# A change to a kernel

A Trainium2 kernel in Tile. Each change is traced through the code before it is run; then its result is given, and at the end why.

## The inputs

From the reference program:

~~~python
D_MODEL = 1024
BATCH = 1
SEQ = 1024
DEPTH = 1
N_META = 16
BLOCK = 128
LEAD_PAD = BLOCK - N_META
SB_HEAD_DIM = 64
SB_WIDTH = D_MODEL // 2
SB_HEADS = SB_WIDTH // SB_HEAD_DIM
HG_HEAD_DIM = 128
HG_WIDTH = D_MODEL - SB_WIDTH
HG_HEADS = HG_WIDTH // HG_HEAD_DIM
MIX_WIDTH = SB_WIDTH + HG_WIDTH
IN_SPLITS = [SB_WIDTH, SB_WIDTH, SB_WIDTH, HG_WIDTH, HG_WIDTH, HG_WIDTH, HG_WIDTH]
IN_PROJ_WIDTH = sum(IN_SPLITS)
N_GROUPS = 4
EXPERTS_PER_GROUP = 8
N_EXPERTS = N_GROUPS * EXPERTS_PER_GROUP
TOP_K_IN_GROUP = 2
EXPERT_FF = D_MODEL // 2
MOE_BLOCK = 128
EPS = 1e-6
kernel_name = 'hymba_stickbreak_hgrn2_hier_moe'
_drawn_inputs = setup_inputs
def setup_inputs(seed: int = 0) -> dict:
    key = jax.random.key(seed)
    ks = jax.random.split(key, 18)
    f32 = jnp.float32
    def nrm(k, shape, scale):
        return jax.random.normal(k, shape, f32) * scale
    return {
        'x': nrm(ks[0], (BATCH, SEQ, D_MODEL), 1.0),
        'meta_tokens': nrm(ks[1], (N_META, D_MODEL), 1.0),
        'lb_logits': nrm(ks[2], (DEPTH + 1, HG_WIDTH), 0.1).at[-1].add(2.0),
        'g_mix': 1.0 + nrm(ks[3], (DEPTH, D_MODEL), 0.02),
        'w_in': nrm(ks[4], (DEPTH, D_MODEL, IN_PROJ_WIDTH), D_MODEL ** -0.5),
        'sb_gain': 1.0 + nrm(ks[5], (DEPTH, SB_WIDTH), 0.02),
        'hg_gain': 1.0 + nrm(ks[6], (DEPTH, HG_WIDTH), 0.02),
        'w_out': nrm(ks[7], (DEPTH, MIX_WIDTH, D_MODEL), MIX_WIDTH ** -0.5),
        'g_ffn': 1.0 + nrm(ks[8], (DEPTH, D_MODEL), 0.02),
        'w_router_group': nrm(ks[9], (DEPTH, D_MODEL, N_GROUPS), D_MODEL ** -0.5),
        'b_router_group': nrm(ks[10], (DEPTH, N_GROUPS), 0.01),
        'w_router_expert': nrm(ks[11], (DEPTH, D_MODEL, N_EXPERTS), D_MODEL ** -0.5),
        'b_router_expert': nrm(ks[12], (DEPTH, N_EXPERTS), 0.01),
        'w_expert_gate': nrm(ks[13], (DEPTH, N_EXPERTS, D_MODEL, EXPERT_FF), D_MODEL ** -0.5),
        'w_expert_up': nrm(ks[14], (DEPTH, N_EXPERTS, D_MODEL, EXPERT_FF), D_MODEL ** -0.5),
        'w_expert_down': nrm(ks[15], (DEPTH, N_EXPERTS, EXPERT_FF, D_MODEL), EXPERT_FF ** -0.5),
        'g_final': 1.0 + nrm(ks[16], (D_MODEL,), 0.02),
    }
def setup_inputs(seed=0):
    import zlib
    import numpy as np
    out = dict(_drawn_inputs(seed))
    spreads = {}
    factors = {'hg_gain': 2.984,
     'b_router_group': 12.435,
     'b_router_expert': 13.881,
     'g_final': 8.188,
     'sb_gain': 3.586,
     'g_ffn': 2.886}
    for name, (base, spread) in spreads.items():
        noise = np.random.default_rng([zlib.crc32(name.encode()), seed]).standard_normal(out[name].shape)
        drawn = base * np.exp(spread * noise) if base else spread * noise
        out[name] = __import__('jax').numpy.asarray(drawn.astype(out[name].dtype))
    for name, factor in factors.items():
        out[name] = (out[name] * factor).astype(out[name].dtype)
    return out
~~~

## The kernel

This version passes the check below. Parts that the changes do not touch are left out, as marked.

~~~python
from contextlib import ExitStack
import concourse.bass as bass
import concourse.tile as tile
from concourse import mybir
from concourse._compat import with_exitstack
F32 = mybir.dt.float32
F32R = mybir.dt.float32r
BF16 = mybir.dt.bfloat16
I32 = mybir.dt.int32
U32 = mybir.dt.uint32
AF = mybir.ActivationFunctionType
ALU = mybir.AluOpType
AX = mybir.AxisListType
PSUM = bass.MemoryType.PSUM
DRAM = bass.MemoryType.DRAM
P = 128
T = 1024
M = 16
W = M + T
NT = T // P
D = 1024
KD = D // P
EPS = 1e-6
def bcast(ap, n):
    return bass.AP(tensor=ap.tensor, offset=ap.offset, ap=[[0, P], [1, n]])
# ... lines 26 to 47 left out
):
# ... lines 49 to 52 left out
    def pool(name, bufs, side="left", **kw):
        return tc.tile_pool(name=name, bufs=bufs, side=side, reuse_waits="tile", **kw)
    const = ctx.enter_context(pool("const", 1))
    dram = ctx.enter_context(tc.tile_pool(name="dram", bufs=1, space=DRAM))
    psum = ctx.enter_context(tc.tile_pool(name="psum", bufs=2, space=PSUM))
    def after(first, then):
        tc.add_manual_dep(then.ins, first.ins.name, mybir.DependencyInfo(mybir.DependencyClass.Sync, mybir.DependencyReason.DATA), reason="pace")
    def bank(tag):
        return psum.tile([P, 512], F32, name=tag, tag=tag)
    def bank4(tag):
        return bank(tag).rearrange("p (a b) -> p a b", b=P)
    ones = const.tile([P, P], F32, name="ones")
    nc.vector.memset(ones, 1.0)
    ident = const.tile([P, P], F32, name="ident")
    nc.gpsimd.affine_select(ident, ones, pattern=[[1, P]], compare_op=ALU.is_equal, fill=0.0,
                            base=0, channel_multiplier=-1)
    small = const.tile([P, 18], F32, name="small")
# ... lines 70 to 72 left out
    nc.scalar.activation(small[:, 17:18], zero, AF.Sigmoid)
    def mixed_rows(i, n):
        return mixed[i // 4].rearrange("(u p) d -> p u d", p=P)[:, i % 4:i % 4 + n, :]
    def rstd_of(pl, ss, n, count, tag, eng=nc.vector):
        np_ = ss.shape[0]
        v = pl.tile([P, 2, n], F32, name=tag, tag=tag)
        eng.tensor_scalar(v[:np_, 0, :], ss, 1.0 / count, EPS, op0=ALU.mult, op1=ALU.add)
        nc.gpsimd.tensor_tensor(v[:np_, 1, :], v[:np_, 0, :], mhalf[:np_, :n], op=ALU.pow)
        return v[:, 1, :]
    NE, NG, EG, C = 32, 4, 8, 112
    rt = ctx.enter_context(pool("rt", 1))
    iota = rt.tile([P, P], F32, name="iota")
    nc.gpsimd.iota(iota, pattern=[[1, P]], base=0, channel_multiplier=0, allow_small_or_imprecise_dtypes=True)
    tokb = rt.tile([P, NT], F32, name="tokb")
    nc.gpsimd.iota(tokb, pattern=[[P, NT]], base=-T, channel_multiplier=1, allow_small_or_imprecise_dtypes=True)
    eid = rt.tile([P, NT, 2], F32, name="eid")
    rank = rt.tile([P, NT, 2], F32, name="rank")
    gate = rt.tile([P, NT, 2], F32, name="gate")
    tab = rt.tile([P, 2, NE], F32, name="tab")
    idx = rt.tile([P, NE], I32, name="idx")
    cnt = rt.tile([P, NE], F32, name="cnt")
    mixed = [dram.tile([4 * P, D], F32, name=f"mixed{i}") for i in range(2)]
    mrows = dram.tile([T, D], F32, name="mrows")
    a_ctx, m_ctx, h_ctx, w_ctx = ExitStack(), ExitStack(), ExitStack(), ExitStack()
    apool = a_ctx.enter_context(pool("apool", 1, side="right"))
    aH = apool.tile([P, KD, W], F32R, name="aH")
    aL = apool.tile([P, KD, W], F32R, name="aL")
    mc = m_ctx.enter_context(pool("mc", 1))
    FULL = [(0, 346), (346, 348), (694, 346)]
    START = [(0, 272), (272, 384), (656, 384)]
    REAL = [(M, 512), (M + 512, 512)]
# ... lines 104 to 107 left out
    gm = att.tile([P, NT + 1, P], F32, name="gm", tag="av", bufs=1).rearrange("p a b -> p (a b)")[:, :D]
    def load_rows(i):
        n = M if i < 0 else P
        xt = att.tile([P, W], F32, name="xt", tag="beta", bufs=4)[:n, :D]
        nc.sync.dma_start(xt, meta_tokens if i < 0 else x2[P * i:P * i + P])
        return xt
    def norm_rows(i, xt):
        n = M if i < 0 else P
        c0 = 0 if i < 0 else M + P * i
        ss = att.tile([P, 1], F32, name="xss")[:n]
        xn = att.tile([P, W], F32, name="xn", tag=("kh", "kl")[i % 2])[:n, :D]
# ... lines 119 to 121 left out
        for h in range(2):
            pt = bank4("tr")
            for k in range(4):
                nc.tensor.transpose(pt[:, k, :n], xn[:, (4 * h + k) * P:(4 * h + k + 1) * P], ident[:n, :n])
            hi = aH[:, 4 * h:4 * h + 4, c0:c0 + n]
            nc.scalar.activation(hi, pt[:, :, :n], AF.Copy)
            done = nc.vector.tensor_sub(aL[:, 4 * h:4 * h + 4, c0:c0 + n], pt[:, :, :n], hi.bitcast(F32))
        return done
    def merge(*streams, until=None):
        live = list(streams)
        while live:
            st = min(live, key=lambda q: q[0])
            try:
                ns = next(st[1])
                st[0] = max(q[0] for q in live) + 1e-3 if ns is None else st[0] + ns / st[2]
            except StopIteration:
                live.remove(st)
                if st is until:
                    return
# ... lines 141 to 144 left out
    def load_block():
        col = next(blocks, None)
        if col is not None:
            raws.append((col, wp.tile([P, KD, P], F32, name="wraw")))
            nc.sync.dma_start(raws[-1][1], w_in_k[:, :, col:col + P])
    def split_block(eng=nc.vector):
        if raws:
            col, raw = raws.pop(0)
            hi = wp.tile([P, KD, P], F32R, name="whi")
            nc.scalar.activation(hi, raw, AF.Copy)
            lo = wp.tile([P, KD, P], F32R, name="wlo")
            eng.tensor_tensor(lo, raw, hi.bitcast(F32), op=ALU.subtract)
            halves.append((col, hi, lo))
    def project_chunk(hi, lo, c0, n, evac, at=None):
        ps = bank("pj")
        for k in range(KD):
            nc.tensor.matmul(ps[:, :n], lhsT=hi[:, k], rhs=aH[:, k, c0:c0 + n], start=k == 0, stop=False)
            nc.tensor.matmul(ps[:, :n], lhsT=hi[:, k], rhs=aL[:, k, c0:c0 + n], start=False, stop=False)
            nc.tensor.matmul(ps[:, :n], lhsT=lo[:, k], rhs=aH[:, k, c0:c0 + n], start=False, stop=k == KD - 1)
            if k == KD // 2 - 1:
                if at is not None:
                    at()
                yield 12 * 0.42 * n
        evac(c0, n, ps[:, :n])
        yield 12 * 0.42 * n
    def project(col, chunks, evac):
        got, hi, lo = halves.pop(0)
        assert got == col
        load_block()
        for ci, (c0, n) in enumerate(chunks):
            yield from project_chunk(hi, lo, c0, n, evac, split_block if ci == 1 else None)
    def to_tokens(stage_t, dst, first, last):
        slots = list(range(first, last))
        while slots:
            grp, slots = slots[:4], slots[4:]
# ... lines 180 to 185 left out
            if grp[0] == 0:
                nc.scalar.activation(dst[:M, 0, :], pt[:M, 0, :], AF.Copy)
                nc.scalar.activation(dst[:, 1:len(grp), :], pt[:, 1:len(grp), :], AF.Copy)
            else:
                nc.scalar.activation(dst[:, grp[0]:grp[-1] + 1, :], pt[:, :len(grp), :], AF.Copy)
    sbg = mc.tile([P, 512], F32, name="sbg")
    hgg = mc.tile([P, 512], F32, name="hgg")
    def pair_tiles():
        QS = [att.tile([P, T], F32R, name=f"qs{h}", tag="qs") for h in range(2)]
        KH = [att.tile([P, W], F32R, name=f"kh{h}", tag="kh") for h in range(2)]
        KL = [att.tile([P, W], F32R, name=f"kl{h}", tag="kl") for h in range(2)]
        V = att.tile([P, NT + 1, P], F32, name="av", bufs=1)
        return QS, KH, KL, V
    def pair_project(pr, QS, KH, KL, V, between):
        vs = stg.tile([P, NT + 1, P], F32, name="stg").rearrange("p a b -> p (a b)")
        def ev_v(c0, n, ps):
            nc.scalar.activation(vs[:, c0:c0 + n], ps, AF.Copy)
        def ev_k(c0, n, ps):
            for h in range(2):
                a, b = slice(64 * h, 64 * h + 64), slice(64 - 64 * h, 128 - 64 * h)
                c = slice(c0, c0 + n)
                nc.scalar.activation(KH[h][a, c], ps[a], AF.Copy)
                nc.vector.tensor_sub(KL[h][a, c], ps[a], KH[h][a, c].bitcast(F32))
                nc.scalar.activation(KH[h][b, c], ps[a], AF.Copy)
                nc.vector.tensor_copy(KL[h][b, c], KL[h][a, c].bitcast(F32))
        def ev_q(c0, n, ps):
            c = slice(c0 - M, c0 - M + n)
            for h in range(2):
                a, b = slice(64 * h, 64 * h + 64), slice(64 - 64 * h, 128 - 64 * h)
                nc.scalar.activation(QS[h][a, c], ps[a], AF.Copy)
                nc.vector.tensor_sub(QS[h][b, c], ps[a], QS[h][a, c].bitcast(F32))
        yield from project(512 + P * pr, FULL, ev_k)
# ... lines 218 to 224 left out
    def pair_attend(pr, QS, KH, KL, V, groups=(4, 4), stored=None):
        beta = {}
        def weights(i, h):
            S = M + P * (i + 1)
            nch = -(-S // 512)
            cut = [(c * S // nch) // 2 * 2 for c in range(nch)] + [S]
            bt = beta[i, h] = att.tile([P, W], F32, name="beta", bufs=4)
            keep = att.tile([P, W + 1], F32, name="keep", bufs=2)
            q = QS[h][:, P * i:P * i + P]
            for a, b in zip(cut[:-1], cut[1:]):
                z = bank("z")
                n = max(b - a, 256)
                nc.tensor.matmul(z[:, :n], lhsT=q, rhs=KH[h][:, a:a + n], start=True, stop=False)
                nc.tensor.matmul(z[:, :n], lhsT=q, rhs=KL[h][:, a:a + n], start=False, stop=True)
                nc.scalar.activation(bt[:, a:b], z[:, :b - a], AF.Sigmoid, scale=0.125)
                nc.scalar.activation(keep[:, a:b], z[:, :b - a], AF.Sigmoid, scale=-0.125)
            d = slice(S - P, S)
            nc.gpsimd.affine_select(bt[:, d], bt[:, d], pattern=[[-1, P]], compare_op=ALU.is_gt,
                                    fill=0.0, base=0, channel_multiplier=1)
# ... lines 244 to 250 left out
        def turn(i, h):
# ... lines 252 to 254 left out
            while slots:
                g, slots = slots[:4], slots[4:]
                pt = bank4("tr")
                t = att.tile([P, 4, P], F32, name="wT", bufs=5)
# ... lines 259 to 263 left out
                if g[0] == 0:
                    nc.vector.tensor_copy(t[:M, 0, :], pt[:M, 0, :])
                    nc.scalar.activation(t[:, 1:len(g), :], pt[:, 1:len(g), :], AF.Copy)
                elif stored is None:
                    nc.vector.tensor_copy(t[:, :len(g), :], pt[:, :len(g), :])
                else:
                    nc.scalar.activation(t[:, :len(g), :], pt[:, :len(g), :], AF.Copy)
                grp.append(t)
            return grp
        def finish(o4, i0, G):
            o8 = o4[:, :G, :].rearrange("p b (h d) -> p (b h) d", d=64)
            y = att.tile([P, 2 * G, 64], F32, name="oy", bufs=1)
            nc.scalar.activation(y, o8, AF.Square)
            ss = att.tile([P, 8], F32, name="oss")
# ... lines 278 to 289 left out
        for i in range(NT):
            end = next(e for e in ends if e > i)
            G = groups[ends.index(end)]
# ... lines 293 to 297 left out
            for h in range(2):
                wT.append(turn(i, h))
                yield 109 * (i + 2)
            for _ in pending:
                pass
            o = bank("o")
            for s in range(i + 2):
                n = M if s == 0 else P
                for h in range(2):
                    a = slice(64 * h, 64 * h + 64)
                    nc.tensor.matmul(o[a, :P], lhsT=V[:n, s, a], rhs=wT[h][s // 4][:n, s % 4, :],
                                     start=s == 0, stop=s == i + 1)
            oT = att.tile([P, P], F32, name="oT", bufs=3)
            nc.scalar.activation(oT, o[:, :P], AF.Copy)
            yield 270 * (i + 2)
            if u == 0:
# ... lines 314 to 318 left out
        if stored is None:
            tail.append(pending)
        else:
            for _ in pending:
                pass
    lbt = mc.tile([8, P], F32, name="lbt")
# ... lines 325 to 327 left out
    lbs = mc.tile([P, 4, 4], F32, name="lbs")
# ... lines 329 to 334 left out
    scT = hgp.tile([P, NT, P], F32, name="scT")
    def make_masks(last):
        for B in (1, 2, 4, 8, 16):
            n = 64 // B
            m = mc.tile([P, n, B], F32, name=f"mask{B}")
            after(last, nc.gpsimd.affine_select(m, ones[:, :64].rearrange("p (n b) -> p n b", b=B), pattern=[[-2 * B, n], [0, B]],
                                                compare_op=ALU.is_ge, fill=0.0, base=0, channel_multiplier=1))
            nc.gpsimd.affine_select(m, m, pattern=[[2 * B, n], [0, B]], compare_op=ALU.is_ge, fill=0.0,
                                    base=B - 1, channel_multiplier=-1)
            masks[B] = m.rearrange("p n b -> p (n b)").bitcast(U32)
        after(last, nc.gpsimd.memset(scT, 0.0))
    def head_tiles():
        Q2 = hgp.tile([P, NT, 192], F32, name="Q2", tag="Q2")
        F = hgp.tile([P, W], F32, name="F", tag="F")
        kR = hgp.tile([P, W], F32, name="kR")
        V = hgp.tile([P, NT + 1, P], F32, name="hv")
        return Q2, F, kR, V
    def head_project(hd, Q2, F, kR, V):
        st = stg.tile([P, NT + 1, P], F32, name="stg").rearrange("p a b -> p (a b)")
        def ev_f(c0, n, ps):
            c = slice(c0, c0 + n)
            nc.scalar.activation(F[:, c], ps, AF.Sigmoid)
            nc.scalar.activation(kR[:, c], ps, AF.Sigmoid, scale=-1.0)
            nc.gpsimd.tensor_scalar(F[:, c], F[:, c], lbc[:, hd:hd + 1], lb[:, hd:hd + 1], op0=ALU.mult, op1=ALU.add)
            nc.gpsimd.tensor_scalar(kR[:, c], kR[:, c], lbc[:, hd:hd + 1], 1.0, op0=ALU.mult, op1=ALU.mult)
        def ev_i(c0, n, ps):
            nc.scalar.activation(st[:, c0:c0 + n], ps, AF.Copy)
        def ev_q(c0, n, ps):
            s = hgp.tile([P, 520], F32, name="hsg", tag="hsg", bufs=2)[:, :512]
            nc.scalar.activation(s, ps, AF.Sigmoid)
            c = (c0 - M) // P
            nc.vector.tensor_tensor(Q2[:, c:c + 4, 0:P], ps.rearrange("p (c t) -> p c t", t=P),
                                    s.rearrange("p (c t) -> p c t", t=P), op=ALU.mult)
# ... lines 368 to 371 left out
        else:
# ... lines 373 to 395 left out
            yield from project_chunk(ih, il, *START[1], ev_i)
            last = norm_rows(7, xs.pop(7))
            make_masks(last)
            nc.sync.dma_start(sbg, bcast(sb_gain, 512))
            nc.sync.dma_start(hgg, bcast(hg_gain, 512))
# ... lines 401 to 406 left out
    def head_gate(hd, G):
        def ev_g(c0, n, ps):
            s = hgp.tile([P, 520], F32, name="hsg", tag="hsg", bufs=2)[:, :512]
            nc.scalar.activation(s, ps, AF.Sigmoid)
            nc.vector.tensor_tensor(s, ps, s, op=ALU.mult)
            c = (c0 - M) // P
            pt = bank4("tr")
            for u in range(4):
                nc.tensor.transpose(pt[:, u, :], s[:, P * u:P * u + P], ident)
            nc.vector.tensor_tensor(G[:, c:c + 4, :], pt, hgg[:, None, P * hd:P * hd + P].to_broadcast([P, 4, P]), op=ALU.mult)
        yield from project(3072 + P * hd, REAL, ev_g)
    def head_scores(qC, Q2, F, kR):
# ... lines 419 to 421 left out
        for B in (1, 2, 4, 8, 16, 32, 64):
# ... lines 423 to 459 left out
            Tn = hgp.tile([P, na], F32, name=f"T{2 * B}", **(dict(tag="hsg", bufs=2) if B == 1 else {}))
# ... lines 461 to 468 left out
    def head_out(hd, qC, Tb, kR, V, g_tile):
        KT = stg.tile([P, NT + 1, P], F32, name="stg")
# ... lines 471 to 473 left out
        Y = hgp.tile([P, NT, P], F32, name="hY", tag="F")
        for g in range(2):
            U = bank4("tr")
# ... lines 477 to 482 left out
            for u in range(4):
                c = 4 * g + u
                S2 = hgp.tile([P, P], F32, name="S", bufs=3)
# ... lines 486 to 489 left out
                S = S2
                nc.tensor.matmul(o[:, u, :], lhsT=scT[:, c, :], rhs=V[:, c + 1, :], start=True, stop=False)
                nc.tensor.matmul(o[:, u, :], lhsT=qC[:, P * c:P * c + P], rhs=S, start=False, stop=True)
                yield 440
            y = Y[:, 4 * g:4 * g + 4, :]
            nc.scalar.activation(y, o, AF.Square)
            ss = hgp.tile([P, 4], F32, name="hss", bufs=2)
            nc.vector.tensor_reduce(ss, y, axis=AX.X, op=ALU.add)
            r = rstd_of(hgp, ss, 4, P, "rh")
            late.append((g, o, y, r))
            if g == 0:
                continue
# ... lines 502 to 507 left out
    for u in range(4):
# ... lines 509 to 516 left out
        qC = hgp.tile([P, T], F32, name="qC")
        rest, g_tile = [], []
        def gate_block():
            g_tile.append(hgp.tile([P, NT, P], F32, name="hG", tag="Q2"))
            yield from head_gate(u, g_tile[0])
        def head_mix():
            Tb = yield from head_scores(qC, Q2, F, kR)
            rest.append(head_out(u, qC, Tb, kR, V, g_tile))
            if u < 3:
                yield from rest[0]
# ... lines 527 to 531 left out
    stored = [0]
    last = [0, pair_attend(3, *pair, groups=(2, 2, 2, 2), stored=stored), 32000]
    side = [0, gate_block(), 52000]
    merge(last, side, until=side)
    w_ctx.close()
    a_ctx.close()
    NA, NB_ = 10, 8
    ringB = ctx.enter_context(pool("ringB", NB_, side="right"))
    wop = o_ctx.enter_context(pool("wop", 2, side="right"))
    FIRST, THEN = (0, 1, 4, 5), (2, 3, 6, 7)
    wo = {q: [ringB.tile([P, 2, D], F32R, name=f"wo{q}{u}", tag="w") for u in range(2)] for q in (0, 2, 1)}
    def split_out(ks, tag):
        raw = {}
        for n, k in enumerate(ks + (None,)):
            if k is not None:
                raw[k] = wop.tile([P, D], F32, name="wraw", **tag)
# ... lines 548 to 550 left out
            j = ks[n - 1]
            hi, lo = (w[:, j % 2, :] for w in wo[j // 2])
            nc.scalar.activation(hi, raw[j], AF.Copy)
            nc.vector.tensor_sub(lo, raw[j], hi.bitcast(F32))
            yield 300
    def router_weights():
        nc.sync.dma_start(gff, bcast(g_ffn, D))
        nc.gpsimd.memset(wr, 0.0)
        nc.sync.dma_start(wr[:, :, :NG], w_router_group[0].rearrange("(k p) n -> p k n", p=P))
        nc.sync.dma_start(wr[:, :, 8:], w_router_expert[0].rearrange("(k p) n -> p k n", p=P))
        nc.sync.dma_start(rbias[:, :NG], bcast(b_router_group, NG))
        nc.sync.dma_start(rbias[:, 8:], bcast(b_router_expert, NE))
        nc.sync.dma_start(grow, g_ffn.rearrange("o (k p) -> (o k) p", p=P))
        gp = bank("tr")
        nc.tensor.transpose(gp[:, :KD], grow, ident[:KD, :KD])
        nc.scalar.activation(gcol[:, :, 0], gp[:, :KD], AF.Copy)
        nc.gpsimd.tensor_tensor(wr, wr, gcol.to_broadcast([P, KD, 8 + NE]), op=ALU.mult)
    def load_mixed(i, k0):
        mx_t = wop.tile([P, 2, 2 * P], F32, name="mxt")
        nc.sync.dma_start(mx_t, mixed_rows(i, 1)[:, 0].rearrange("p (a c) -> p a c", a=2)[:, :, P * k0:P * k0 + 2 * P])
        return mx_t
    def load_sum(i, src):
        ht = wop.tile([P, D], F32, name="ht")
        nc.sync.dma_start(ht, src[P * i:P * i + P])
        return ht
    def turn_mixed(mx_t):
        mH = wop.tile([P, 4, P], F32R, name="mH")
        mL = wop.tile([P, 4, P], F32R, name="mL")
        pt = bank4("tr")
        for k in range(4):
            nc.tensor.transpose(pt[:, k, :], mx_t[:, k // 2, k % 2 * P:k % 2 * P + P], ident)
        nc.scalar.activation(mH, pt, AF.Copy)
        nc.vector.tensor_sub(mL, pt, mH.bitcast(F32))
        return mH, mL
    def half(h, ks, mH, mL, ht):
        hps = bank("pj")
        c = slice(512 * h, 512 * h + 512)
        for k, j in enumerate(ks):
            hi, lo = (w[:, j % 2, c] for w in wo[j // 2])
            nc.tensor.matmul(hps, lhsT=mH[:, k], rhs=hi, start=k == 0, stop=False)
            nc.tensor.matmul(hps, lhsT=mH[:, k], rhs=lo, start=False, stop=False)
            nc.tensor.matmul(hps, lhsT=mL[:, k], rhs=hi, start=False, stop=k == 3)
        nc.vector.tensor_add(ht[:, c], hps, ht[:, c])
        return 2600
    rings = [None, ringB]
    def piece(shape, n):
        return rings[0 if 2 <= n % (NA + NB_) < 2 + NA else 1].tile(shape, F32, name="w", tag="w")
    FLY = [1]
    flying = []
    def paced(t, src):
        flying.append(nc.sync.dma_start(t, src))
        if len(flying) > FLY[0]:
            after(flying[-1 - FLY[0]], flying[-1])
    def load_piece(sel, part, n):
        if part < 4:
            j, w = part // 2, (w_expert_gate, w_expert_up)[part % 2]
            t = piece([P, 4, 512], n)
            paced(t, w[0, sel].rearrange("o (p k) n -> p (o k) n", p=P)[:, 4 * j:4 * j + 4, :])
        else:
            j = part - 4
            t = piece([P, 2, D], n)
            paced(t, w_expert_down[0, sel].rearrange("o (p k) n -> p (o k) n", p=P)[:, 2 * j:2 * j + 2, :])
        return t
    pieces = []
    def load_until(n):
        while len(pieces) < min(n, 6 * NE):
            e, part = divmod(len(pieces), 6)
            pieces.append(load_piece(slice(e, e + 1), part, len(pieces)))
    def route(i, rp, r):
        V = nc.vector
        lg = wk.tile([P, 8 + NE], F32, name="lg", bufs=1)
        V.scalar_tensor_tensor(lg, rp[:, :8 + NE], r, rbias, op0=ALU.mult, op1=ALU.add)
        gl8, le = lg[:, :8], lg[:, 8:].rearrange("p (g e) -> p g e", g=NG)
        gm8 = wk.tile([P, 8], F32, name="gm8")
        V.max(gm8, gl8)
        gi = wk.tile([P, 8], U32, name="gi")
        V.max_index(gi, gm8, gl8)
        out_of = wk.tile([P, NG], F32, name="outof", bufs=1)
        V.tensor_tensor(out_of, iota[:, :NG], gi[:, 0:1].to_broadcast([P, NG]), op=ALU.not_equal)
        V.scalar_tensor_tensor(le, out_of[:, :, None].to_broadcast([P, NG, EG]), -3.0e38, le, op0=ALU.mult, op1=ALU.add)
        e8 = wk.tile([P, 8], F32, name="e8")
        V.max(e8, lg[:, 8:])
        ei = wk.tile([P, 8], U32, name="ei")
        V.max_index(ei, e8, lg[:, 8:])
        A = wk.tile([P, 2, NE], F32, name="A", bufs=1)
        V.tensor_tensor(A, iota[:, None, :NE].to_broadcast([P, 2, NE]), ei[:, 0:2, None].to_broadcast([P, 2, NE]), op=ALU.is_equal)
        As = wk.tile([P, NE], F32R, name="As", bufs=1)
        V.tensor_add(As, A[:, 0, :], A[:, 1, :])
        return A, As, (gl8, gm8, e8, ei)
    def gates(i, A, gl8, gm8, e8, ei):
        V = nc.vector
        d = wk.tile([P, NG], F32, name="gd", bufs=1)
        V.tensor_scalar(d, gl8[:, :NG], gm8[:, 0:1], None, op0=ALU.subtract)
        dv = wk.tile([P, 2], F32, name="dv")
        V.tensor_sub(dv[:, 0:1], e8[:, 0:1], e8[:, 1:2])
        V.tensor_sub(dv[:, 1:2], e8[:, 1:2], e8[:, 0:1])
        sp = wk.tile([P, NG], F32, name="gsp", bufs=1)
        sn = wk.tile([P, NG], F32, name="gsn", bufs=1)
# ... lines 649 to 653 left out
        pg = wk.tile([P, 2], F32, name="pg")
# ... lines 655 to 658 left out
        gv = wk.tile([P, 2, NE], F32, name="gv", bufs=1)
        V.tensor_tensor(gv, A, gate[:, i, :, None].to_broadcast([P, 2, NE]), op=ALU.mult)
        return gv
    def place(i, A, As, at):
        V = nc.vector
        rp = bank("tr")
        nc.tensor.matmul(rp[:, :NE], lhsT=ones, rhs=asum, start=True, stop=False)
        nc.tensor.matmul(rp[:, :NE], lhsT=tri, rhs=As, start=False, stop=True)
        tv = wk.tile([P, 2, NE], F32R, name="tv", bufs=1)
        V.tensor_scalar(tv, A, tokb[:, i:i + 1], None, op0=ALU.mult)
        jk = wk.tile([P, 2, NE], F32, name="rj", bufs=1)
        V.tensor_tensor(jk, A, rp[:, None, :NE].to_broadcast([P, 2, NE]), op=ALU.mult)
        V.tensor_reduce(rank[:, i, :], jk, axis=AX.X, op=ALU.add)
        ohs = wk.tile([P, 2, C], F32R, name="soh", bufs=1)
# ... lines 673 to 696 left out
    NF = 4
    ready = []
    def out_project():
        units = [(i, 0) for i in range(NF, NT)] + [(i, j) for i in range(NF) for j in range(2)] + [(i, 1) for i in range(NF, NT)]
        def norm(i, ht, mt, ss):
            if i < NT - 1:
                nc.gpsimd.dma_start(out2[P * i:P * i + P], ht)
            v = wk.tile([P, 2], F32, name="rm")
            nc.vector.tensor_scalar(v[:, 0:1], ss[:, 0:1], ss[:, 1:2], EPS, op0=ALU.add, op1=ALU.add)
            nc.gpsimd.tensor_tensor(v[:, 1:2], v[:, 0:1], mhalf[:, 0:1], op=ALU.pow)
            r = v[:, 1:2]
            nc.vector.scalar_tensor_tensor(mt, ht.rearrange("t (p k) -> t k p", k=KD), r, gff.rearrange("t (p k) -> t k p", k=KD),
                                           op0=ALU.mult, op1=ALU.mult)
            nc.gpsimd.dma_start(mrows[P * i:P * i + P, :], mt.rearrange("t k p -> t (k p)"))
            if i == NT - 1:
                nc.gpsimd.dma_start(out2[P * i:P * i + P], ht)
            return r
        def turn_h(ht, hT, h):
            pt = bank4("tr")
            for k in range(4):
                nc.tensor.transpose(pt[:, k, :], ht[:, (4 * h + k) * P:(4 * h + k + 1) * P], ident)
            nc.scalar.activation(hT[:, 4 * h:4 * h + 4, :], pt, AF.Copy)
        def logits(rp, hT, h):
            for k in range(4 * h, 4 * h + 4):
                nc.tensor.matmul(rp[:, :8 + NE], lhsT=hT[:, k, :], rhs=wr[:, k, :], start=k == 0, stop=k == KD - 1)
        def sums_of(u):
            i, j = units[u]
            return load_sum(i, x2 if j == 0 else out2) if j == 0 or i >= NF else ht
# ... lines 725 to 728 left out
        for u, (i, j) in enumerate(units):
# ... lines 730 to 736 left out
            if rings[0]:
                load_until(min(len(pieces) + 2, NA + (2 if (0 in [v[1] for v in units[u:]]) else 6)))
            yield half(0, ks, *mHL, ht)
            if j == 1:
                mt = wk.tile([P, KD, P], F32, name="mt", bufs=1)
                ss = wk.tile([P, 2], F32, name="ss2")
                sq = mt.rearrange("t k p -> t (k p)")
                nc.scalar.activation(sq[:, :512], ht[:, :512], AF.Square, scale=D ** -0.5, accum_out=ss[:, 0:1])
            if was:
                hT = wop.tile([P, KD, P], F32, name="mT", bufs=1)
                rp = bank("tr")
                for h in range(2):
                    turn_h(was[1], hT, h)
                    yield 440
                for h in range(2):
                    logits(rp, hT, h)
                    yield 850
                placing = place(was[0], *route(was[0], rp, was[2]))
# ... lines 755 to 759 left out
            else:
                hT = wop.tile([P, KD, P], F32, name="mT", bufs=1)
                turn_h(ht, hT, 0)
            for ns in placing:
                yield ns
                break
            if not more:
                rp = bank("z")
                logits(rp, hT, 0)
            yield half(1, ks, *mHL, ht)
            if j == 1:
                nc.scalar.activation(sq[:, 512:], ht[:, 512:], AF.Square, scale=D ** -0.5, accum_out=ss[:, 1:2])
            yield from placing
            if not more:
                turn_h(ht, hT, 1)
                logits(rp, hT, 1)
            if j == 1:
                was = i, ht, norm(i, ht, mt, ss)
# ... lines 778 to 785 left out
    def all_sums():
        yield from split_out(FIRST, dict(tag="ht", bufs=2))
        load_until(2)
        sums = out_project()
        while len(wo) < 4:
            yield next(sums)
        for _ in split_out(THEN, dict(tag="mT", bufs=1)):
            for _ in range(2):
                yield next(sums)
        router_weights()
        ready.append(True)
        yield from sums
    side = [last[0], all_sums(), 45000]
    hout = [last[0], rest[0], 50000]
    merge(last, side, hout, until=hout)
    h_ctx.close()
    wk = o_ctx.enter_context(pool("wk", 2, side="right"))
    wo[3] = [wk.tile([P, 2, D], F32R, name=f"wo3{u}", bufs=1) for u in range(2)]
    gff = wk.tile([P, D], F32, name="gff", bufs=1)
    wr = wk.tile([P, KD, 8 + NE], F32, name="wr", bufs=1)
    rbias = wk.tile([P, 8 + NE], F32, name="rbias", bufs=1)
    nc.vector.memset(rbias, -3.0e38)
    gcol = wk.tile([P, KD, 1], F32, name="gcol", bufs=1)
    grow = wk.tile([KD, P], F32, name="grow", bufs=1)
    tri = wk.tile([P, P], F32R, name="tri", bufs=1)
    nc.gpsimd.affine_select(tri, ones, pattern=[[1, P]], compare_op=ALU.is_gt, fill=0.0, base=0, channel_multiplier=-1)
    asum = wk.tile([P, NE], F32, name="asum", bufs=1)
    nc.vector.memset(asum, 0.0)
    merge(last, side, until=last)
    m_ctx.close()
    rings[0] = ctx.enter_context(pool("ringA", NA))
    merge(side)
    load_until(NA + NB_)
    FLY[0] = 3
    o_ctx.close()
    ex = ctx.enter_context(pool("ex", 1))
    NX = 2
    xgs = [ex.tile([P, D], F32, name=f"xg{u}") for u in range(NX)]
    for t in xgs:
        nc.gpsimd.memset(t, 0.0)
    spl = ctx.enter_context(pool("spl", 3))
    def gather(dst, src, ix):
        nc.gpsimd.indirect_dma_start(out=dst, out_offset=None, in_=src,
                                     in_offset=bass.IndirectOffsetOnAxis(ap=ix, axis=0),
                                     bounds_check=T - 1, oob_is_err=False)
    def expert_tokens(xg):
        for h in range(2):
            pt = bank4("tr")
            for k in range(4):
                nc.tensor.transpose(pt[:, k, :C], xg[:C, (4 * h + k) * P:(4 * h + k + 1) * P], ident[:C, :C])
            yield slice(4 * h, 4 * h + 4), pt[:, :, :C]
    def gather_in(e):
        gather(xgs[e % NX][:C], mrows[:, :], idx[:C, e:e + 1])
    def expert_in(e):
        mH = ex.tile([P, KD, C], F32R, name="emH", bufs=2)
        mL = ex.tile([P, KD, C], F32R, name="emL", bufs=2)
        for s4, pt in expert_tokens(xgs[e % NX]):
            nc.scalar.activation(mH[:, s4, :], pt, AF.Copy)
            nc.vector.tensor_sub(mL[:, s4, :], pt, mH[:, s4, :].bitcast(F32))
        if e + NX < NE:
            gather_in(e + NX)
        return mH, mL
    def split(w):
        wh = spl.tile([P, 2, 512], F32R, name="wh")
        wl = spl.tile([P, 2, 512], F32R, name="wl")
        nc.scalar.activation(wh, w, AF.Copy)
        nc.vector.tensor_sub(wl, w, wh.bitcast(F32))
        return wh, wl
    def hidden(gps, ups):
        hb = ex.tile([P, 4, P], F32, name="hb", bufs=2)[:C]
        nc.scalar.activation(hb, gps.rearrange("t (p k) -> t k p", k=4), AF.Silu)
        nc.vector.tensor_tensor(hb, ups.rearrange("t (p k) -> t k p", k=4), hb, op=ALU.mult)
        return hb
    def turn_hidden(hb):
        pt = bank4("tr")
        for k in range(4):
            nc.tensor.transpose(pt[:, k, :C], hb[:, k, :], ident[:C, :C])
        return pt[:, :, :C]
    def add_rows(y, ix):
        nc.gpsimd.indirect_dma_start(out=out2, out_offset=bass.IndirectOffsetOnAxis(ap=ix, axis=0), in_=y, in_offset=None,
                                     bounds_check=T - 1, oob_is_err=False, compute_op=ALU.add)
    def three(ps, aH, aL, wh, wl, k, last):
        for u in range(2):
            nc.tensor.matmul(ps, lhsT=aH[:, k + u], rhs=wh[:, u], start=k + u == 0, stop=False)
            nc.tensor.matmul(ps, lhsT=aH[:, k + u], rhs=wl[:, u], start=False, stop=False)
            nc.tensor.matmul(ps, lhsT=aL[:, k + u], rhs=wh[:, u], start=False, stop=k + u == last)
    steps = []
    for e in range(NE + 1):
        at = (2, 3, 4, 5) if e < NE - 1 else (1, 1, 2, 2)
        for c in range(8):
            if e < NE:
                steps.append((True, e, c))
            if e > 0:
                steps += [(False, e - 1, d) for d in range(4) if at[d] == c]
    AHEAD = 2
    halves = []
    for e in range(NX):
        gather_in(e)
    mHL = [expert_in(0)]
    live = {}
    def run_steps(upto):
        for n in range(live.get("n", 0), min(upto + AHEAD, len(steps) + AHEAD)):
            live["n"] = n + 1
            if n < len(steps):
                first, e, c = steps[n]
                if first:
                    w = pieces[6 * e + 2 * (c // 4) + c % 2][:, 2 * (c // 2 % 2):2 * (c // 2 % 2) + 2, :]
                else:
                    w = pieces[6 * e + 4 + c % 2][:, :, 512 * (c // 2):512 * (c // 2) + 512]
                halves.append(split(w))
            if n >= AHEAD:
                step(*steps[n - AHEAD], *halves.pop(0))
    def step(first, e, c, wh, wl):
        if first:
            if c == 0:
                live["g"], live["u"] = bank("pj")[:C], bank("z")[:C]
                load_until(6 * e + 18)
            if c == 4 and e + 1 < NE:
                mHL.append(expert_in(e + 1))
            three(live["gu"[c % 2]], *mHL[e], wh, wl, 2 * (c // 2), KD - 1)
            if c == 7:
                live["hb"] = hidden(live["g"], live["u"])
            if (c == 1 - (e == NE - 1) and 0 < e) or (c == 7 and e == NE - 1):
                pt = turn_hidden(live["hb"])
                hH = live["hH"] = ex.tile([P, 4, C], F32R, name="hH")
                hL = live["hL"] = ex.tile([P, 4, C], F32R, name="hL")
                nc.scalar.activation(hH, pt, AF.Copy)
                nc.vector.tensor_sub(hL, pt, hH.bitcast(F32))
        else:
            if c == 0:
                live["y"] = ex.tile([P, D], F32, name="y")[:C]
            if c % 2 == 0:
                live["yps"] = bank("o")[:C]
            three(live["yps"], live["hH"], live["hL"], wh, wl, 2 * (c % 2), 3)
            if c % 2 == 1:
                h = slice(256 * (c - 1), 256 * (c - 1) + 512)
                nc.scalar.activation(live["y"][:, h], live["yps"], AF.Copy, scale=tab[:C, 1, e:e + 1])
            if c == 3 and e < NE - 1:
                add_rows(live["y"], idx[:C, e:e + 1])
    run_steps(12)
    most = rt.tile([P, 1], F32, name="most")
    nc.vector.tensor_reduce(most, cnt, axis=AX.X, op=ALU.max)
    mosti = rt.tile([P, 1], I32, name="mosti")
    nc.vector.tensor_copy(mosti, most)
    biggest = nc.values_load(mosti[0:1, 0:1], min_val=0, max_val=T)
    run_steps(steps.index((True, NE - 1, 0)))
    NR = -(-T // C) - 1
    NB = NR * NE
    with tc.If(biggest > C):
        bb = ex.tile([P, 2, NR, NE], F32, name="bb", tag="emL", bufs=2)
        nc.gpsimd.iota(bb[:, 0], pattern=[[C, NR], [0, NE]], base=C, channel_multiplier=0, allow_small_or_imprecise_dtypes=True)
        nc.gpsimd.iota(bb[:, 1], pattern=[[0, NR], [1, NE]], base=0, channel_multiplier=0, allow_small_or_imprecise_dtypes=True)
        flags = xgs[(NE - 1) % NX].bitcast(I32)[:, :2 * NR * NE].rearrange("p (a r e) -> p a r e", a=2, r=NR)
        nc.vector.tensor_tensor(flags[:, 0], cnt[:, None, :].to_broadcast([P, NR, NE]), bb[:, 0], op=ALU.is_gt)
        nc.vector.tensor_copy(flags[:, 1], bb[:, 1])
        bf = bb.rearrange("p a r e -> p a (r e)")
        fl = flags.rearrange("p a r e -> p a (r e)")
        flying.clear()
        with tc.For_i(0, NB, 1) as b:
            wanted = nc.values_load(fl[0:1, 0, bass.ds(b, 1)], min_val=0, max_val=1)
            with tc.If(wanted > 0):
                ev = nc.values_load(fl[0:1, 1, bass.ds(b, 1)], min_val=0, max_val=NE - 1,
                                    engines=[mybir.EngineType.SP])
                cur = ex.tile([P, 2], F32, name="cur")
                nc.vector.tensor_copy(cur, bf[:, :, bass.ds(b, 1)].rearrange("p a b -> p (a b)"))
                mine = ex.tile([P, 2, NT * 2], F32, name="mine")
# ... lines 952 to 954 left out
                for q in range(2 * NT):
                    i, j = divmod(q, 2)
                    oh = ex.tile([P, C], F32, name="boh", bufs=2)
                    nc.vector.tensor_scalar(oh, iota[:, :C], mine[:, 1, q:q + 1], mine[:, 0, q:q + 1], op0=ALU.is_equal, op1=ALU.mult)
                    mv = ex.tile([P, 2], F32, name="bmv", bufs=2)
                    nc.vector.tensor_copy(mv[:, 0:1], tokb[:, i:i + 1])
                    nc.vector.tensor_copy(mv[:, 1:2], gate[:, i, j:j + 1])
                    nc.tensor.matmul(tp[:C, 0:2], lhsT=oh, rhs=mv, start=q == 0, stop=q == 2 * NT - 1)
                bt = ex.tile([P, 2], F32, name="bt")
                nc.vector.tensor_copy(bt[:C], tp[:C, :2])
                bi = ex.tile([P, 1], I32, name="bi")
                nc.vector.tensor_scalar(bi[:C], bt[:C, 0:1], float(T), None, op0=ALU.add)
                ws = [load_piece(bass.ds(ev, 1), part, 6 * NE + part) for part in range(6)]
                mT = ex.tile([P, KD, C], F32, name="emT", tag="emH", bufs=2)
                gather(xgs[NE % NX][:C], mrows[:, :], bi[:C, 0:1])
                for s4, pt in expert_tokens(xgs[NE % NX]):
                    nc.scalar.activation(mT[:, s4, :], pt, AF.Copy)
                gps, ups = bank("pj")[:C], bank("z")[:C]
                for k in range(KD):
                    for q, ps in ((0, gps), (1, ups)):
                        nc.tensor.matmul(ps, lhsT=mT[:, k], rhs=ws[2 * (k // 4) + q][:, k % 4, :], start=k == 0, stop=k == KD - 1)
                hT = ex.tile([P, 4, C], F32, name="hT", tag="hH")
                nc.scalar.activation(hT, turn_hidden(hidden(gps, ups)), AF.Copy)
                y = ex.tile([P, D], F32, name="y")[:C]
                for h in range(2):
                    c = slice(512 * h, 512 * h + 512)
                    yps = bank("o")[:C]
                    for k in range(4):
                        nc.tensor.matmul(yps, lhsT=hT[:, k, :], rhs=ws[4 + k // 2][:, k % 2, c], start=k == 0, stop=k == 3)
                    nc.scalar.activation(y[:, c], yps, AF.Copy, scale=bt[:C, 1:2])
                add_rows(y, bi[:C, 0:1])
    run_steps(len(steps))
# ... lines 987 to 992 left out
    def last_norm(z, n):
        ss = ex.tile([P, 1], F32, name="fss", bufs=2)[:n]
        nc.scalar.activation(z[:n, 1], z[:n, 0], AF.Square, accum_out=ss)
        r = rstd_of(ex, ss, 1, D, "rf", nc.gpsimd)
        nc.vector.scalar_tensor_tensor(z[:n, 0], z[:n, 0], r[:n], gfi[:n], op0=ALU.mult, op1=ALU.mult)
    zs = []
    for i in range(NT):
        zs.append(piece([P, 2, D], 6 * NE + 8 + i))
        nc.sync.dma_start(zs[i][:, 0], out2[P * i:P * i + P])
    for i in range(NT):
        last_norm(zs[i], P)
        nc.sync.dma_start(out2[P * i:P * i + P], zs[i][:, 0])
    nc.vector.tensor_add(z[:C, 0], z[:C, 0], live["y"])
    last_norm(z, C)
    nc.gpsimd.indirect_dma_start(out=out2, out_offset=bass.IndirectOffsetOnAxis(ap=own, axis=0), in_=z[:C, 0], in_offset=None,
                                 bounds_check=T - 1, oob_is_err=False)
_INS = ['x', 'meta_tokens', 'lb_logits', 'g_mix', 'w_in', 'sb_gain', 'hg_gain', 'w_out', 'g_ffn',
        'w_router_group', 'b_router_group', 'w_router_expert', 'b_router_expert',
        'w_expert_gate', 'w_expert_up', 'w_expert_down', 'g_final']
_OUTS = [((1, 1024, 1024), 'float32')]
def kernel(**inputs):
# ... lines 1014 to 1017 left out
    from concourse.bass_utils import run_bass_kernel_spmd as _run
    nc = _bacc.Bacc("TRN2", target_bir_lowering=False, num_devices=1)
    arrays, args = {}, []
    for name in _INS:
        a = _np.ascontiguousarray(inputs[name])
        arrays[f"in_{name}_dram"] = a
        args.append(nc.dram_tensor(f"in_{name}_dram", a.shape, _mybir.dt.from_np(a.dtype), kind="ExternalInput").ap())
    for i, (shape, dtype) in enumerate(_OUTS):
        dt = _mybir.dt.from_np(_np.dtype(dtype))
        args.append(nc.dram_tensor(f"out_{i}_dram", shape, dt, kind="ExternalOutput").ap())
# ... lines 1028 to 1033 left out
~~~

## The check

Each version is built for the chip and then run in the instruction-level simulator with its race detector on. The run must end, and the outputs must be finite and agree with the reference within bounds. A version can fail by a data race, a semaphore race, a deadlock, NaN or inf, wrong values, a read of memory that it has not written, or a refusal by the build. The simulator fills memory that was never written with NaN and refuses most reads of bytes that still belong to an earlier tile. Tile gives a tile its slot at its first write; tiles of one tag take their slots in the order in which the code first writes them, while other ready work may be reordered; a deadlock over slots is found when the kernel is built.

## Change 1, to the kernel above

~~~diff
--- before.py
+++ after.py
@@ -79,7 +79,7 @@
         eng.tensor_scalar(v[:np_, 0, :], ss, 1.0 / count, EPS, op0=ALU.mult, op1=ALU.add)
         nc.gpsimd.tensor_tensor(v[:np_, 1, :], v[:np_, 0, :], mhalf[:np_, :n], op=ALU.pow)
         return v[:, 1, :]
-    NE, NG, EG, C = 32, 4, 8, 112
+    NE, NG, EG, C = 32, 4, 8, 104
     rt = ctx.enter_context(pool("rt", 1))
     iota = rt.tile([P, P], F32, name="iota")
     nc.gpsimd.iota(iota, pattern=[[1, P]], base=0, channel_multiplier=0, allow_small_or_imprecise_dtypes=True)
@@ -833,15 +833,16 @@
             pt = bank4("tr")
             for k in range(4):
                 nc.tensor.transpose(pt[:, k, :C], xg[:C, (4 * h + k) * P:(4 * h + k + 1) * P], ident[:C, :C])
-            yield slice(4 * h, 4 * h + 4), pt[:, :, :C]
+            yield h, pt[:, :, :C]
     def gather_in(e):
         gather(xgs[e % NX][:C], mrows[:, :], idx[:C, e:e + 1])
     def expert_in(e):
-        mH = ex.tile([P, KD, C], F32R, name="emH", bufs=2)
-        mL = ex.tile([P, KD, C], F32R, name="emL", bufs=2)
-        for s4, pt in expert_tokens(xgs[e % NX]):
-            nc.scalar.activation(mH[:, s4, :], pt, AF.Copy)
-            nc.vector.tensor_sub(mL[:, s4, :], pt, mH[:, s4, :].bitcast(F32))
+        mH, mL = [], []
+        for h, pt in expert_tokens(xgs[e % NX]):
+            mH.append(ex.tile([P, 4, C], F32R, name=f"emH{h}", bufs=2))
+            mL.append(ex.tile([P, 4, C], F32R, name=f"emL{h}", bufs=2))
+            nc.scalar.activation(mH[h], pt, AF.Copy)
+            nc.vector.tensor_sub(mL[h], pt, mH[h].bitcast(F32))
         if e + NX < NE:
             gather_in(e + NX)
         return mH, mL
@@ -851,8 +852,8 @@
         nc.scalar.activation(wh, w, AF.Copy)
         nc.vector.tensor_sub(wl, w, wh.bitcast(F32))
         return wh, wl
-    def hidden(gps, ups):
-        hb = ex.tile([P, 4, P], F32, name="hb", bufs=2)[:C]
+    def hidden(gps, ups, **kw):
+        hb = ex.tile([P, 4, P], F32, name="hb", **kw)[:C]
         nc.scalar.activation(hb, gps.rearrange("t (p k) -> t k p", k=4), AF.Silu)
         nc.vector.tensor_tensor(hb, ups.rearrange("t (p k) -> t k p", k=4), hb, op=ALU.mult)
         return hb
@@ -866,9 +867,10 @@
                                      bounds_check=T - 1, oob_is_err=False, compute_op=ALU.add)
     def three(ps, aH, aL, wh, wl, k, last):
         for u in range(2):
-            nc.tensor.matmul(ps, lhsT=aH[:, k + u], rhs=wh[:, u], start=k + u == 0, stop=False)
-            nc.tensor.matmul(ps, lhsT=aH[:, k + u], rhs=wl[:, u], start=False, stop=False)
-            nc.tensor.matmul(ps, lhsT=aL[:, k + u], rhs=wh[:, u], start=False, stop=k + u == last)
+            hi, lo = (t[(k + u) // 4][:, (k + u) % 4] for t in (aH, aL))
+            nc.tensor.matmul(ps, lhsT=hi, rhs=wh[:, u], start=k + u == 0, stop=False)
+            nc.tensor.matmul(ps, lhsT=hi, rhs=wl[:, u], start=False, stop=False)
+            nc.tensor.matmul(ps, lhsT=lo, rhs=wh[:, u], start=False, stop=k + u == last)
     steps = []
     for e in range(NE + 1):
         at = (2, 3, 4, 5) if e < NE - 1 else (1, 1, 2, 2)
@@ -899,7 +901,7 @@
         if first:
             if c == 0:
                 live["g"], live["u"] = bank("pj")[:C], bank("z")[:C]
-                load_until(6 * e + 18)
+                load_until(min(6 * e + NA + NB_, 6 * NE))
             if c == 4 and e + 1 < NE:
                 mHL.append(expert_in(e + 1))
             three(live["gu"[c % 2]], *mHL[e], wh, wl, 2 * (c // 2), KD - 1)
@@ -916,7 +918,7 @@
                 live["y"] = ex.tile([P, D], F32, name="y")[:C]
             if c % 2 == 0:
                 live["yps"] = bank("o")[:C]
-            three(live["yps"], live["hH"], live["hL"], wh, wl, 2 * (c % 2), 3)
+            three(live["yps"], [live["hH"]], [live["hL"]], wh, wl, 2 * (c % 2), 3)
             if c % 2 == 1:
                 h = slice(256 * (c - 1), 256 * (c - 1) + 512)
                 nc.scalar.activation(live["y"][:, h], live["yps"], AF.Copy, scale=tab[:C, 1, e:e + 1])
@@ -932,7 +934,7 @@
     NR = -(-T // C) - 1
     NB = NR * NE
     with tc.If(biggest > C):
-        bb = ex.tile([P, 2, NR, NE], F32, name="bb", tag="emL", bufs=2)
+        bb = ex.tile([P, 2, NR, NE], F32, name="bb", tag="emL0", bufs=2)
         nc.gpsimd.iota(bb[:, 0], pattern=[[C, NR], [0, NE]], base=C, channel_multiplier=0, allow_small_or_imprecise_dtypes=True)
         nc.gpsimd.iota(bb[:, 1], pattern=[[0, NR], [1, NE]], base=0, channel_multiplier=0, allow_small_or_imprecise_dtypes=True)
         flags = xgs[(NE - 1) % NX].bitcast(I32)[:, :2 * NR * NE].rearrange("p (a r e) -> p a r e", a=2, r=NR)
@@ -965,16 +967,16 @@
                 bi = ex.tile([P, 1], I32, name="bi")
                 nc.vector.tensor_scalar(bi[:C], bt[:C, 0:1], float(T), None, op0=ALU.add)
                 ws = [load_piece(bass.ds(ev, 1), part, 6 * NE + part) for part in range(6)]
-                mT = ex.tile([P, KD, C], F32, name="emT", tag="emH", bufs=2)
+                mT = [ex.tile([P, 4, C], F32, name=f"emT{h}", tag=f"emH{h}", bufs=2) for h in range(2)]
                 gather(xgs[NE % NX][:C], mrows[:, :], bi[:C, 0:1])
-                for s4, pt in expert_tokens(xgs[NE % NX]):
-                    nc.scalar.activation(mT[:, s4, :], pt, AF.Copy)
+                for h, pt in expert_tokens(xgs[NE % NX]):
+                    nc.scalar.activation(mT[h], pt, AF.Copy)
                 gps, ups = bank("pj")[:C], bank("z")[:C]
                 for k in range(KD):
                     for q, ps in ((0, gps), (1, ups)):
-                        nc.tensor.matmul(ps, lhsT=mT[:, k], rhs=ws[2 * (k // 4) + q][:, k % 4, :], start=k == 0, stop=k == KD - 1)
+                        nc.tensor.matmul(ps, lhsT=mT[k // 4][:, k % 4], rhs=ws[2 * (k // 4) + q][:, k % 4, :], start=k == 0, stop=k == KD - 1)
                 hT = ex.tile([P, 4, C], F32, name="hT", tag="hH")
-                nc.scalar.activation(hT, turn_hidden(hidden(gps, ups)), AF.Copy)
+                nc.scalar.activation(hT, turn_hidden(hidden(gps, ups, tag="y")), AF.Copy)
                 y = ex.tile([P, D], F32, name="y")[:C]
                 for h in range(2):
                     c = slice(512 * h, 512 * h + 512)
~~~

### Trace

1. Hunks in order.
 - `C` goes from 112 to 104. It reaches every `[:C]` slice, `ohs`, `boh`, `hH`, `hL`, `NR` and the `biggest > C` test.
 - `expert_tokens` yields `h` instead of a slice. `expert_in` makes lists of two half tiles, tags `emH0/emH1/emL0/emL1`, two slots each.
 - `hidden` takes `**kw`, so tag `hb` now has the pool default of one slot.
 - `three` indexes lists of tiles.
 - `load_until` gets a new argument expression.
 - The second-half call wraps `hH` and `hL` in lists.
 - `bb` moves to tag `emL0`.
 - The overflow block uses `mT` as two tiles in `emH0/emH1`, and its `hidden` goes to tag `y`.

2. C = 104 in the block count. `NR = -(-1024 // 104) - 1`: 1024/104 is 9.85, so 10 - 1 = 9. At 112, 1024/112 is 9.14, again 9. `NB` stays 288. Coverage is 104 * 10 = 1040 ranks, above 1024, so no rank is lost. `bb` thresholds run 104, 208, ..., 936. `flags` takes 2 * 9 * 32 = 576 int32 columns of a 1024-column `xg` tile, which fits.

3. Does a lower C drop tokens? Ranks 104 to 111 of a full expert leave the main block. The guard is `with tc.If(biggest > C)` with the same name, and the iota has `base=C` and step `C`, so the second block starts at rank 104. `ohs`, printed as `[P, 2, C]`, follows the name. The lines of `place` that build `idx` and `tab` are left out (673 to 696), as are 952 to 954 and 987 to 992; nothing is inferred about a literal there.

4. Reads past C. `gather` fills `xgs[..][:C]`, the transposes read `xg[:C, ...]` with `ident[:C, :C]`, and the output is `pt[:, k, :C]`. Only 104 columns of each 128-column block are written, and `pt[:, :, :C]` reads just those. Out-of-bounds indices leave the rows alone, and they hold the `memset` zero or earlier finite rows (`for t in xgs: nc.gpsimd.memset(t, 0.0)`). The outputs `bank("pj")[:C]` and the reads `gps`, `ups` have 104 partitions on both sides. No NaN source appears.

5. Half tiles, by hand. For e = 0: h = 0 gives `emH0`, `emL0` shaped `[P, 4, 104]`, each written whole by `nc.scalar.activation(mH[h], pt, AF.Copy)` and the subtract; h = 1 gives `emH1`, `emL1`. At that point `mH[h]` exists because the append precedes its use. Shapes agree: `pt` is `[P, 4, 104]`. The subtract has one PSUM input, `pt`, and one SBUF input, within the PSUM page's limit of one PSUM tensor input for VectorE.
 In `three`, k = 2 * (c // 2) is 0, 0, 2, 2, 4, 4, 6, 6. For k + u = 0..3 the index is tile 0, column 0..3; for 4..7 it is tile 1, column 0..3. This equals the old `aH[:, k + u]`. Start is at k + u = 0 and stop at 7.
 With `[live["hH"]]`, k + u is 0..3 and the tile index is always 0. Both operands stay F32R.

6. Slots of the four tags. Expert e + 1 is built at c = 4 of expert e. It takes the slots of expert e - 1, whose last matmul was step (True, e - 1, 7), traced earlier. First trip: experts 0 and 1 take the two slots. Middle trip: expert 17, built at (True, 16, 4), takes those of 15. Last: expert 31, built at (True, 30, 4), takes those of 29. No wait points forward.

7. Does one `hb` slot deadlock? `hb` of e is written at (True, e, 7) and read by `turn_hidden` at (True, e + 1, 1), or c = 0 when e + 1 = 31. The next `hb` is written at (True, e + 1, 7), after that read. For e = 31: `hb(30)` is read at c = 0, then at c = 7 `hidden` writes `hb(31)` and the second clause of the same step turns it. Each release comes before the next allocation. Closed in the straight part.

8. What is live across the If? `run_steps(steps.index((True, NE - 1, 0)))` executes steps up to (True, 30, 7). So `hb(30)` is written and not yet read when the If starts. An overflow `hidden` in tag `hb` with one slot would wait for a read that comes after the If. The changed call is `hidden(gps, ups, tag="y")`, so that slot is not asked for. Is `y` free there? At e = 30, `at` is (2, 3, 4, 5), so (False, 29, 3) and its `add_rows` are traced before the If. Expert 30's `y` begins at (True, 31, 1), after it. Inside one trip, `hb` in `y` is read by the four transposes; `y` is first written after them. On the next trip, the slot is freed by `add_rows`. No cycle.

9. Other overflow tags. At the If, `emH0/emH1/emL0` each hold expert 31's live tile in one slot; the other was expert 30's, with all its reads in steps (True, 30, 0) to (True, 30, 7). `bb` takes the free `emL0` slot and keeps it through the loop; nothing in the loop asks for `emL0`. `emT0` and `emT1` take the free `emH0` and `emH1` slots. No later expert asks for any: `e + 1 < NE` is false at e = 31. `hT` in `hH` finds expert 29's `hH` fully read by (False, 29, 3).

10. Overflow operands. `mT[k // 4][:, k % 4]` for k = 0..7 covers both tiles, each written whole by `nc.scalar.activation(mT[h], pt, AF.Copy)`. The weights `ws[2 * (k // 4) + q][:, k % 4, :]` are unchanged and pair with the same k. The loop name `h` is rebound by the later `for h in range(2)` with no stale use between.

11. Space. Old `emH` + `emL`: 4 * 8 * 112 * 4 = 14336 bytes. New: three tags at 2 * 1664 and `emL0` at 2 * max(1664, 2304) = 4608, in total 14592, up 256. `hb` gives back 2048; `hH`, `hL`, `boh` shrink. The pool gets smaller.

12. Loading. `min(6 * e + NA + NB_, 6 * NE)` is 6e + 18 with NA = 10 and NB_ = 8, and the loop itself already caps at `6 * NE`. The sequence of pieces is identical.

13. Weighing. No fault was found on the printed lines. The riskiest new access is the overflow `hb` sharing the single `y` slot while `hb(30)` stays live over the If; it is closed by `hidden(gps, ups, tag="y")` together with `add_rows` of expert 29 before the branch. The remaining doubt is in the unseen lines that use C. The forecast is that the version will pass.

Verdict before the run: it passes the check (chance of passing: 88 in 100).

### Result

The version passed the check.

## Why change 1 passed

A near version deadlocked:

~~~text
DeadlockException: Deadlock detected!
Tile hb_13030 (needed by I-12834, BassTileConditionalBlock from kernel.py::934) is waiting for a slot of tag 'hb' (without tag= or offset=, a tile's tag is its name) of pool 'ex' (bufs=1); all of that tag's slots are held by hb_12831.
Tile wh_13076 (needed by I-13078, InstActivation from kernel.py::851) is waiting for a slot of tag 'wh' (without tag= or offset=, a tile's tag is its name) of pool 'spl' (bufs=3); all of that tag's slots are held by wh_12811, wh_12821, wh_13055.
If the tiles on a line above must be live at the same time, raise bufs= for their tag or give some of them another tag.
  line 1028, in kernel: with _tile.TileContext(nc) as tc:
~~~

From that version to this one (the hunks that bear on the fault; 5 others are left out):

~~~diff
--- before.py
+++ after.py
@@ -852,6 +853,6 @@
         nc.vector.tensor_sub(wl, w, wh.bitcast(F32))
         return wh, wl
-    def hidden(gps, ups):
-        hb = ex.tile([P, 4, P], F32, name="hb")[:C]
+    def hidden(gps, ups, **kw):
+        hb = ex.tile([P, 4, P], F32, name="hb", **kw)[:C]
         nc.scalar.activation(hb, gps.rearrange("t (p k) -> t k p", k=4), AF.Silu)
         nc.vector.tensor_tensor(hb, ups.rearrange("t (p k) -> t k p", k=4), hb, op=ALU.mult)
@@ -966,14 +968,14 @@
                 nc.vector.tensor_scalar(bi[:C], bt[:C, 0:1], float(T), None, op0=ALU.add)
                 ws = [load_piece(bass.ds(ev, 1), part, 6 * NE + part) for part in range(6)]
-                mT = ex.tile([P, KD, C], F32, name="emT", tag="emH", bufs=2)
+                mT = [ex.tile([P, 4, C], F32, name=f"emT{h}", tag=f"emH{h}", bufs=2) for h in range(2)]
                 gather(xgs[NE % NX][:C], mrows[:, :], bi[:C, 0:1])
-                for s4, pt in expert_tokens(xgs[NE % NX]):
-                    nc.scalar.activation(mT[:, s4, :], pt, AF.Copy)
+                for h, pt in expert_tokens(xgs[NE % NX]):
+                    nc.scalar.activation(mT[h], pt, AF.Copy)
                 gps, ups = bank("pj")[:C], bank("z")[:C]
                 for k in range(KD):
                     for q, ps in ((0, gps), (1, ups)):
-                        nc.tensor.matmul(ps, lhsT=mT[:, k], rhs=ws[2 * (k // 4) + q][:, k % 4, :], start=k == 0, stop=k == KD - 1)
+                        nc.tensor.matmul(ps, lhsT=mT[k // 4][:, k % 4], rhs=ws[2 * (k // 4) + q][:, k % 4, :], start=k == 0, stop=k == KD - 1)
                 hT = ex.tile([P, 4, C], F32, name="hT", tag="hH")
-                nc.scalar.activation(hT, turn_hidden(hidden(gps, ups)), AF.Copy)
+                nc.scalar.activation(hT, turn_hidden(hidden(gps, ups, tag="y")), AF.Copy)
                 y = ex.tile([P, D], F32, name="y")[:C]
                 for h in range(2):
~~~

Most breakable is `hb` across `with tc.If(biggest > C):`. `run_steps(steps.index((True, NE - 1, 0)))` ends after step (True, 30, 7), which has just written expert 30's `hb`. Its reader, `turn_hidden(live["hb"])`, runs at (True, 31, 0), traced after the branch. With `bufs=2` gone, tag `hb` has one slot, from `pool("ex", 1)`.

The near version's overflow block called `hidden(gps, ups)`, which asked for that same slot. Its message says so: `hb_13030`, needed by I-12834, a BassTileConditionalBlock, waits while `hb_12831`, likely expert 30's tile, holds the only slot. The block needs a slot that only a read after the block can free. The `wh` line is likely the follow-on: likely the two splits made ahead by `AHEAD = 2` and one later split fill its 3 slots.

This version calls `hidden(gps, ups, tag="y")`. The `y` slot is free: `add_rows` of expert 29 precedes the branch and expert 30's `y` is first written at (False, 30, 1), which follows (True, 31, 1) and so comes after the branch. Within a trip the transposes read `hb` before `y` is written. In the original passing kernel, `bufs=2` gave the overflow call the second slot.

The deciding rule, that a tile waits for a slot of its own tag, comes from the message.

On a chip. No chip run of this version is shown, and a pass in the simulator leaves that open.

The trace in hindsight. Step 8 decided it: it found `hb(30)` live over the If, named the wait of a one-slot `hb`, and showed `y` free there; the near version's message bears out the wait, and the pass bears out the free slot. Recounted: `NR` is 9 and `NB` 288 at both capacities; 4 * 8 * 112 * 4 = 14336 and 3 * 3328 + 4608 = 14592, up 256 bytes. One detail of step 8 is false: expert 30's `y` does not begin at (True, 31, 1), since first-half steps do not touch `y`; its `tile()` call is in (False, 30, 0), the step after that one, and its first write is in (False, 30, 1). Both still come after the branch, so the conclusion of step 8 stands. Step 3 left open the hidden lines of `place` and others that use `C`; the pass settles that doubt for the checked input only. Whether a trip of the overflow loop ran is not shown.

To carry over. When a change cuts a tag to one slot, check every caller inside a Tile `If` for a tile of that tag written before the block and read only after it; if the two tiles must be live at the same time, a caller there needs a slot that is free at the block, from another tag or from a larger `bufs`.
